# A change to a kernel

A Trainium2 kernel in Tile for eight cores. Each change is traced through the code before it is run; then its result is given, and at the end why.

## The inputs

From the reference program:

~~~python
D_MODEL = 1024
BATCH = 1
SEQ = 256
DEPTH = 2
GRID_W = 64
CTX_LEN = 256
EPS = 1e-6
GLA_HEADS = 4
GLA_DV = D_MODEL // 2 // GLA_HEADS
GLA_DK = GLA_DV // 2
GLA_RANK = 16
GLA_NORMALIZER = 16.0
GLA_CHUNK = 64
CONV_CH = D_MODEL // 2
CONV_WIDTH = 31
ATT_HEAD_DIM = 128
ATT_HEADS = D_MODEL // ATT_HEAD_DIM
ATT_KV_HEADS = max(1, ATT_HEADS // 4)
ATT_BLOCK = 128
ROPE_THETA = 10000.0
MOE_GROUPS = 4
MOE_EXPERTS_PER_GROUP = 4
MOE_EXPERTS = MOE_GROUPS * MOE_EXPERTS_PER_GROUP
MOE_TOP_K = 2
MOE_HIDDEN = D_MODEL // 2
N_EVEN = (DEPTH + 1) // 2
N_ODD = DEPTH // 2
EVEN_SPLITS = [GLA_HEADS * GLA_DK, GLA_HEADS * GLA_DK, GLA_HEADS * GLA_DV, GLA_HEADS * GLA_DV,
               GLA_RANK, GLA_RANK, CONV_CH, CONV_CH]
EVEN_IN = int(sum(EVEN_SPLITS))
EVEN_MIX = GLA_HEADS * GLA_DV + CONV_CH
ODD_IN = (ATT_HEADS + 2 * ATT_KV_HEADS) * ATT_HEAD_DIM
ODD_MIX = ATT_HEADS * ATT_HEAD_DIM
kernel_name = "hybrid_gla_conv_gqa_hmoe_dit"
~~~

The reference program's inputs, by name, type and shape, before any split over the cores:

~~~text
x: bfloat16 [1, 256, 1024]
c: bfloat16 [1, 1024]
ctx: bfloat16 [1, 256, 1024]
c_ctx: bfloat16 [1024]
ada_w: bfloat16 [2, 1024, 6144]
ada_b: bfloat16 [2, 6144]
even_w_in: bfloat16 [1, 1024, 2592]
even_dec_w_f: bfloat16 [1, 16, 256]
even_dec_b_f: bfloat16 [1, 256]
even_dec_w_b: bfloat16 [1, 16, 256]
even_dec_b_b: bfloat16 [1, 256]
even_gla_norm_g: bfloat16 [1, 128]
even_conv_w: bfloat16 [1, 31, 1, 512]
even_conv_b: bfloat16 [1, 512]
even_conv_norm_g: bfloat16 [1, 512]
even_conv_norm_b: bfloat16 [1, 512]
even_w_out: bfloat16 [1, 1024, 1024]
odd_w_in: bfloat16 [1, 1024, 1536]
odd_q_norm_g: bfloat16 [1, 128]
odd_k_norm_g: bfloat16 [1, 128]
odd_w_out: bfloat16 [1, 1024, 1024]
moe_w_group: bfloat16 [2, 1024, 4]
moe_b_group: bfloat16 [2, 4]
moe_w_router: bfloat16 [2, 1024, 4, 4]
moe_b_router: bfloat16 [2, 4, 4]
moe_w_gate: bfloat16 [2, 16, 1024, 512]
moe_w_up: bfloat16 [2, 16, 1024, 512]
moe_w_down: bfloat16 [2, 16, 512, 1024]
final_norm_g: bfloat16 [1024]
~~~

## The kernel

This version passes the check below. Parts that the changes do not touch are left out, as marked.

~~~python
from concourse import mybir
import concourse.bass as bass
import numpy as np
from contextlib import ExitStack
import ml_dtypes
G = [list(range(8))]
A = mybir.AluOpType
F = mybir.ActivationFunctionType
X = mybir.AxisListType.X
bf = mybir.dt.bfloat16
f32 = mybir.dt.float32
hf = mybir.dt.float16
ALL = ("core_a", "core_b", "hbm")
HD = ("core_a", "core_b")
EPS = 1e-6
def dump(nc, name, ap):
    pass
def input_shard_spec():
    return {
        "c": (None, ALL),
        "c_ctx": (ALL,),
        "ada_w": (None, ALL, None),
# ... lines 23 to 35 left out
    same = (i[:, None] // 64) == (i[None, :] // 64)
# ... lines 37 to 54 left out
def rope_table():
    t = np.arange(256)
    inv = 10000.0 ** (-np.arange(32) / 32.0)
    ang = np.concatenate([(t // 64)[:, None] * inv, (t % 64)[:, None] * inv], axis=1)
    cos2 = np.repeat(np.cos(ang), 2, axis=1)
    s = np.sin(ang)
    sin2 = np.stack([-s, s], axis=-1).reshape(256, 128)
    return np.concatenate([cos2, sin2], axis=1).astype(np.float32)
def kernel(tc, ins, outs):
    nc = tc.nc
    V, S, P, T = nc.vector, nc.scalar, nc.gpsimd, nc.tensor
# ... lines 66 to 68 left out
    with tc.sbuf_pool(name="sb", bufs=1) as sb, tc.psum_pool(name="ps", bufs=1) as psp, ExitStack() as stack:
        early = stack.enter_context(tc.sbuf_pool(name="early", bufs=1))
        cur = [early]
        def st(shape, dt=bf, name=None):
            return cur[0].tile(shape, dt, name=name)
        def pt_(shape, dt=bf, name=None):
            return sb.tile(shape, dt, name=name)
        def ps32(name="p"):
            return psp.tile([128, 512], f32, name=name, tag="bank", bufs=8)
        def psbf(name="pt", dt=bf):
            return psp.tile([128, 1024], dt, name=name, tag="bank", bufs=8)
        last = {"act": None, "table": None}
        def after(inst, dep, kind=mybir.DependencyClass.NoSync):
            tc.add_manual_dep(inst.ins, dep.ins.name, mybir.DependencyInfo(kind, mybir.DependencyReason.DATA), reason="order")
        def table(name):
            i = S.preload_act_table_set(name)
            if last["act"] is not None:
                after(i, last["act"])
            last["table"] = i
        def act(o, i, f, **kw):
            r = S.activation(o, i, f, **kw)
            if last["table"] is not None:
                after(r, last["table"])
            last["act"] = r
            return r
# ... lines 94 to 98 left out
        wd = pt_([128, 2, 4, 1024], name="wd")
        adaw = (ada0[:], wd[:].rearrange("p e f n -> p (e f n)")[:, 0:6144])
        xin = st([128, 4, 1024], name="xin")
        vr = st([96, 128], name="vr")
# ... lines 103 to 113 left out
        def wsl(dst, start, n, eng=None):
            return nc.sync.dma_start(out=dst, in_=win[:, bass.ds(start, n)].rearrange("(k p) n -> p k n", p=128))
# ... lines 116 to 121 left out
        for t in range(4):
            nc.sync.dma_start(out=xin[:, t], in_=ins["ctx" if t < 2 else "x"][0, 128 * (t % 2):128 * (t % 2) + 128, :])
        nc.scalar.dma_start(out=adaw[0][:, 0:2048], in_=ins["ada_w"][0, :, 0:2048])
        cw = st([32, 128], name="cw")
        nc.sync.dma_start(out=cst[:, 0:128], in_=cdram[:, 0:128])
# ... lines 127 to 141 left out
        def big(o, i, behind=None):
            d = nc.sync.dma_start(out=o, in_=i)
            if len(bulk) >= depth[0]:
                after(d, bulk[-depth[0]], mybir.DependencyClass.Sync)
            if behind is not None:
                after(d, behind, mybir.DependencyClass.Sync)
            bulk.append(d)
        def wcol(dst, start):
            big(dst, win[:, bass.ds(start, 64)].rearrange("(k p) n -> p k n", p=128))
        wcol(wv[:], 512 + 64 * pid)
        wcol(wk[:, :, 0:64], 256 + 64 * hd)
        wcol(wq[:, :, 0:64], 64 * hd)
        wcol(wrc[:, :, 2, :], 2080 + 64 * pid)
        wcol(wrc[:, :, 1, :], 1568 + 64 * pid)
        wcol(wrc[:, :, 0, :], 1024 + 64 * pid)
        depth[0] = 2
        big(adaw[0][:, 2048:4096], ins["ada_w"][0, :, 2048:4096])
        big(adaw[0][:, 4096:6144], ins["ada_w"][0, :, 4096:6144])
        for q in range(3):
            big(adaw[1][:, 2048 * q:2048 * q + 2048], ins["ada_w"][1, :, 2048 * q:2048 * q + 2048])
        fn8 = st([8, 128], name="fn8")
        nc.sync.dma_start(out=fn8[:], in_=ins["final_norm_g"][:].rearrange("(r f) -> r f", f=128))
        xo = st([64, 1024], name="xo")
        nc.sync.dma_start(out=xo[0:32, :], in_=ins["ctx"][0, bass.ds(pid * 32, 32), :])
        nc.sync.dma_start(out=xo[32:64, :], in_=ins["x"][0, bass.ds(pid * 32, 32), :])
        v4 = st([128, 3, 4], name="v4")
        nc.sync.dma_start(out=v4[:, 1, :], in_=ins["even_conv_norm_g"][0].rearrange("(q j) -> q j", j=4))
        nc.sync.dma_start(out=v4[:, 2, :], in_=ins["even_conv_norm_b"][0].rearrange("(q j) -> q j", j=4))
        for r in range(4):
            nc.sync.dma_start(out=v4[32 * r:32 * r + 32, 0, :], in_=ins["even_gla_norm_g"][0].rearrange("(q j) -> q j", j=4))
        wout = pt_([128, 2, 4, 1024], name="wout")
        for h in range(2):
            for j in range(2):
                big(wout[:, h, 2 * j:2 * j + 2], ins["even_w_out"][0].rearrange("(h q j) n -> q h j n", h=2, j=4)[:, h, 2 * j:2 * j + 2])
        rw = pt_([128, 2, 8, 20], name="rw")
        rb = pt_([1, 2, 20], name="rb")
        for l in range(2):
            nc.sync.dma_start(out=rw[:, l, :, 0:4], in_=ins["moe_w_group"][l].rearrange("(k p) n -> p k n", p=128))
            nc.sync.dma_start(out=rw[:, l, :, 4:20], in_=ins["moe_w_router"][l].rearrange("(k p) g e -> p k (g e)", p=128))
        nc.sync.dma_start(out=rb[0:1, :, 0:4], in_=ins["moe_b_group"][:, :].unsqueeze(0))
        nc.sync.dma_start(out=rb[0:1, :, 4:20], in_=ins["moe_b_router"][:, :, :].rearrange("l g e -> l (g e)").unsqueeze(0))
        def down_weights(l, wd, behind=None, part=slice(0, 4)):
            for h, e in [(h, e) for h in range(2) for e in range(2)][part]:
                big(wd[:, e, 2 * h:2 * h + 2], ins["moe_w_down"][l, e].rearrange("(k p) n -> p k n", p=128)[:, 2 * h:2 * h + 2], behind=behind)
        def moe_weights(l, mk, tiles, behind=None, part=slice(0, 8)):
            wg, wu = tiles
            for e, h, w_, nm in [(e, h, w_, nm) for e in range(2) for h in range(2) for w_, nm in ((wg, "gate"), (wu, "up"))][part]:
                ks = slice(4 * h, 4 * h + 4)
                big(w_[:, e, ks], ins["moe_w_" + nm][l, e].rearrange("(k p) n -> p k n", p=128)[:, ks], behind=behind)
        mw0 = tuple(pt_([128, 2, 8, 512], name=n_ + "0") for n_ in ("wg", "wu"))
        moe_weights(0, None, mw0, part=slice(0, 2))
        owin = pt_([128, 8, 1536], name="owin")
        ropet = nc.inline_tensor(rope_table(), name="ropet")
        rope = pt_([128, 256], f32, name="rope")
        V.memset(rope[64:96, 0:128], 1.0)
        V.memset(rope[64:96, 128:256], 0.0)
        for j in (0, 1, 3):
            nc.sync.dma_start(out=rope[32 * j:32 * j + 32, :], in_=ropet[bass.ds(pid * 32, 32), :])
        gqk0 = pt_([128, 128], name="gqk0")
        nc.sync.dma_start(out=gqk0[0:64, :], in_=ins["odd_q_norm_g"][:, :].broadcast_to([64, 128]))
        nc.sync.dma_start(out=gqk0[64:128, :], in_=ins["odd_k_norm_g"][:, :].broadcast_to([64, 128]))
        iot = pt_([128, 64], f32, name="iot")
        iotd = nc.inline_tensor(np.tile(np.arange(64, dtype=np.float32) - 1000.0, (128, 1)), name="iotd")
        nc.sync.dma_start(out=iot[:], in_=iotd[:, :])
        wup = pt_([128, 256], name="wup")
        V.memset(wup[:], 0.0)
        eps = pt_([128, 1], f32, name="eps")
        V.memset(eps[:], EPS)
        onef = pt_([1, 128], f32, name="onef")
        V.memset(onef[:], 1.0)
        sel2 = pt_([2, 64], f32, name="sel2")
        P.tensor_copy(sel2[:], cst[0:2, 896:960])
        identh = pt_([128, 128], hf, name="identh")
        V.tensor_copy(identh[:], ident)
        def tt(o, a, b, op, eng=None):
            return (eng or V).tensor_tensor(o, a, b, op)
        def rstd_from(dst, src, scale):
            act(dst, src, F.Ln, scale=scale, bias=eps[0:dst.shape[0], :])
            act(dst, dst, F.Exp, scale=-0.5)
        def log_sigmoid(o, i, tmp, behind=None):
            r = act(tmp, i, F.Abs)
            if behind is not None:
                after(r, behind)
            act(tmp, tmp, F.Exp, scale=-1.0)
            act(tmp, tmp, F.Ln, bias=1.0)
            return V.scalar_tensor_tensor(o, i, 0.0, tmp, A.min, A.subtract)
        def sigmoid(o, i, behind=None):
            log_sigmoid(o, i, o, behind)
            act(o, o, F.Exp)
        def collective(dst, srcs, kind, pat, dsts=None, **kw):
            with tc.collective(replica_groups=G, shared_outs=[dst], sems=1) as cc:
                (r,) = cc.sems
                inc = 0
                for d, s_ in zip(dsts or [dst], srcs):
                    inc += cc.remote_dma_broadcast_einops(d, s_, remote_sem=r, **{kind: pat}, **kw)
                cc.wait_inc(r, inc, acquire=[dst])
        def warm(n, behind=None):
            p = ps32()
            for i in range(n):
                m = T.matmul(p[:, 0:256], lhsT=wup[:, 0:128], rhs=wup[:], start=True, stop=True)
                if behind is not None and i == 0:
                    after(m, behind)
            return m
        th = st([128, 2], f32, name="th")
        act(th[:], c_sb[:], F.Exp, scale=-1.0)
        sc_ = st([128, 2], hf, name="silc")
        V.tensor_scalar(th[:], th[:], 1.0, None, A.add)
        V.reciprocal(th[:], th[:])
        tt(sc_[:], th[:], c_sb[:], A.mult)
        vrT = pt_([128, 96], f32, name="vrT")
        adab = vrT[:]
        def adabias():
            pv = psbf()
            T.transpose(pv[:, 0:96], vr[:], ident[0:96, 0:96])
            bias_copy.append(V.tensor_copy(vrT[:], pv[:, 0:96]))
        sent, bias_copy, m0r = [], [], []
        def mod_part(pieces, name):
# ... lines 259 to 261 left out
            for l, a, b in pieces:
                for q in range(a, b):
                    T.matmul(pm[:, 2 * j:2 * j + 2], lhsT=adaw[l][:, 128 * q:128 * q + 128], rhs=sc_[:], start=True, stop=True)
                    j += 1
            ms = st([128, 2 * n], f32, name=name + "s")
            sent.append(V.tensor_copy(ms[:], pm[:, 0:2 * n]))
            mg = st([128, 8, 2 * n], f32, name=name + "g")
            collective(mg[:], [ms[:]], "repeat", "R p f -> S p R f")
            adabias()
            mr = pt_([128, n, 2], f32, name=name)
            m0r.append(V.tensor_reduce(mr[:].rearrange("p n c -> p (n c)"), mg[:].rearrange("p r f -> p f r"), X, A.add))
            j = 0
            for l, a, b in pieces:
                tt(mr[:, j:j + b - a, :], mr[:, j:j + b - a, :], adab[:, 48 * l + a:48 * l + b].unsqueeze(2).broadcast_to([128, b - a, 2]), A.add)
                j += b - a
            return mr
        m0 = mod_part([(0, 0, 16)], "m0")
        m0l = V.tensor_scalar(m0[:, 8:16, :], m0[:, 8:16, :], 1.0, None, A.add)
        ss = st([128, 4], f32, name="ss")
        h0 = st([128, 8, 512], hf, name="h0")
# ... lines 282 to 300 left out
        wzT = st([32, 8, 128], name="wzT")
        S.copy(wzT[:].rearrange("p k f -> p (k f)"), pz[0:32, :])
        pv2 = psbf()
        taps = T.transpose(pv2[:, 0:32], cw[:], ident[0:32, 0:32])
# ... lines 305 to 311 left out
        def diags(n, eng):
            for _ in range(n):
                if eng is P:
                    diagd[1] -= 1
                t = diagd[1] if eng is P else diagd[0]
                if eng is V:
                    diagd[0] += 1
                d_ = eng.tensor_scalar(diag[:, t, :], ident, cwT[:, t:t + 1], None, A.mult)
                if eng is V:
                    after(d_, m0l)
# ... lines 322 to 326 left out
        def wdec(w2):
            pw = ps32()
            for k in range(4):
                m_ = T.matmul(pw[:, 128 * k:128 * k + 128], lhsT=wzT[:, 4 * w2 + k, :], rhs=dwb[:], start=True, stop=True)
                if w2 == 0 and k == 0:
                    after(m_, h0l[0])
            after((S.copy, V.tensor_copy)[w2](wvz[:, 4 * w2:4 * w2 + 4, 64:192], pw[:].rearrange("p (k f) -> p k f", k=4)), m0l)
        h0l = [None]
        def h0t(ks, h):
            b_ = psbf(dt=hf)
            for j, k in enumerate(ks):
                for t in range(2):
                    h0l[0] = T.transpose(b_[:, 256 * j + 128 * t:256 * j + 128 * t + 128], xn[:, 2 * h + t, 128 * k:128 * k + 128], identh[:])
            for j, k in enumerate(ks):
                c = slice(256 * j, 256 * j + 256)
                if h == 0:
                    act(h0[:, k, 0:256], b_[:, c], F.Identity, scale=m0[:, 8 + k, 0:1], bias=m0[:, k, 0:1])
                else:
                    V.tensor_scalar(h0[:, k, 256:512], b_[:, c], m0[:, 8 + k, 1:2], m0[:, k, 1:2], A.mult, A.add)
        KG = (range(0, 2), range(2, 5), range(5, 8))
        h0t(KG[0], 0)
# ... lines 348 to 360 left out
        for k, t in [(k, t) for k in range(8) for t in range(4)]:
            T.matmul(pvz[t // 2][:, t % 2, :], lhsT=h0[:, k, 128 * t:128 * t + 128], rhs=wvz[:, k, :], start=(k == 0 and t % 2 == 0), stop=False, skip_group_check=True)
            if k == 7:
                T.matmul(pvz[t // 2][:, t % 2, 64:192], lhsT=ones[0:1, :], rhs=decb[:], start=False, stop=True, skip_group_check=True)
        for h in range(2):
            V.tensor_copy(vt[:, 2 * h:2 * h + 2, :], pvz[h][:, :, 0:64])
        def chan(w):
            pp = ps32()
            for k in range(8):
                mi = T.matmul(pp[0:64, 0:256], lhsT=wrc[:, k, w, :], rhs=h0[:, k, 0:256], start=(k == 0), stop=(k == 7))
                if w == 2 and k == 0:
                    after(mi, taps)
                T.matmul(pp[64:128, 0:256], lhsT=wrc[:, k, w, :], rhs=h0[:, k, 256:512], start=(k == 0), stop=(k == 7))
            return pp
# ... lines 375 to 380 left out
        for h in range(2):
            a_ = az[:, 256 * h:256 * h + 256]
            a3 = a_.rearrange("p (t f) -> p t f", t=2)
            act(a3, pvz[h][:, :, 64:192], F.Abs)
            act(a_, a_, F.Exp, scale=-1.0)
            azl = act(a_, a_, F.Ln, bias=1.0)
            V.scalar_tensor_tensor(la[:, 2 * h:2 * h + 2, :], pvz[h][:, :, 64:192], 0.0, a3, A.min, A.subtract)
        pA = ps32()
        for t in range(4):
            T.matmul(pA[0:64, 128 * t:128 * t + 128], lhsT=la[:, t, 0:64], rhs=mskf, start=True, stop=True)
            T.matmul(pA[64:128, 128 * t:128 * t + 128], lhsT=la[:, t, 64:128], rhs=mskb, start=True, stop=True)
        pL = ps32()
        for t in range(4):
# ... lines 394 to 404 left out
        def qproj(ks):
            for k in ks:
                T.matmul(pq[:], lhsT=wq[:, k, :], rhs=h0[:, k, :], start=(k == 0), stop=(k == 7))
# ... lines 408 to 422 left out
        for t in range(4):
            for h in range(2):
                rr = slice(64 * h, 64 * h + 64)
                T.matmul(pU[h][:, 64 * t:64 * t + 64], lhsT=ktt[rr, t, :], rhs=vt[rr, t, :], start=True, stop=True)
        Us = zsb[:].rearrange("p t (h f) -> p (t h) f", h=2)
        for h in range(2):
# ... lines 429 to 431 left out
            for t in range(4):
                c = 2 * t + h
                s_ = 3 - c if c < 4 else 11 - c
                S.copy(Us[64:128, s_, :], pu[64:128, t, :])
        Ts = az[:].rearrange("p (s f) -> p s f", s=8)
        Ss = st([128, 8, 64], name="Ss")
# ... lines 438 to 441 left out
        for s_ in range(7):
            S.copy(Ss[0:64, s_ + 1, :], Ts[0:64, s_, :])
            ssl = P.tensor_copy(Ss[64:128, bo[s_ + 1], :], Ts[64:128, s_, :])
            if s_ < 6:
                V.scalar_tensor_tensor(Ts[:, s_ + 1, :], Ts[:, s_, :], eL[:, s_:s_ + 1], Us[:, s_ + 1, :], A.mult, A.add)
        patf, patb = ps32(), ps32()
        for t in range(4):
            c = slice(128 * t, 128 * t + 128)
            T.matmul(patf[:, c], lhsT=kt[0:64, c], rhs=qt[0:64, c], start=True, stop=True)
            T.matmul(patb[:, c], lhsT=kt[64:128, c], rhs=qt[64:128, c], start=True, stop=True)
        atf = st([128, 4, 128], hf, name="atf")
        atb = st([128, 4, 128], hf, name="atb")
        P.memset(atf[:], 0.0)
        P.memset(atb[:], 0.0)
        imsk = st([128, 2, 128], mybir.dt.uint16, name="imsk")
        after(V.tensor_copy(imsk[:].rearrange("p a b -> p (a b)"), cst[:, 128:384]), m0l)
        V.copy_predicated(atf[:], imsk[:, 0:1, :].broadcast_to([128, 4, 128]), patf[:].rearrange("p (t f) -> p t f", t=4))
        V.copy_predicated(atb[:], imsk[:, 1:2, :].broadcast_to([128, 4, 128]), patb[:].rearrange("p (t f) -> p t f", t=4))
        sg = st([128, 256], f32, name="sg")
        u = st([128, 286], hf, name="u")
        P.memset(u[:, 0:15], 0.0)
        P.memset(u[:, 271:286], 0.0)
        sigmoid(sg[:], pcg[:, 0:256], azl)
        tt(u[:, 15:271], pca[:, 0:256], sg[:], A.mult)
        tt(qs[:], qt[:].rearrange("p (c t) -> p c t", c=8), eL[:, 8:16].unsqueeze(2).broadcast_to(C8), A.mult)
        pr_ = chan(0)
        pc = ps32()
        def taps_of(ts):
            for t in ts:
                r_ = T.matmul(pc[:, 0:256], lhsT=diag[:, t, :], rhs=u[:, t:t + 256], start=(t == 0), stop=(t == 30))
            return r_
        cl = taps_of(range(14))
        po = ps32()
        PO = [(r, i, slice(64 * r, 64 * r + 64), slice(128 * i, 128 * i + 128), 2 * r + i) for r in range(2) for i in range(2)]
        for r, i, rr, c, t in PO:
            m_ = T.matmul(po[rr, c], lhsT=vt[:, t, :], rhs=atf[:, t, :], start=(i == 0), stop=False, skip_group_check=True)
            if t == 0:
                after(m_, cl)
            T.matmul(po[rr, c], lhsT=vt[:, t, :], rhs=atb[:, t, :], start=False, stop=False, skip_group_check=True)
        rsil = st([128, 256], f32, name="rsil")
        rg = st([128, 8, 32], hf, name="rg")
        sigmoid(rsil[:], pr_[:, 0:256])
        tt(rg[:].rearrange("p s t -> p (s t)"), pr_[:, 0:256], rsil[:], A.mult)
        taps_of(range(14, 31))
        cv = st([128, 8, 32], hf, name="cv")
        act(cv[:].rearrange("p s t -> p (s t)"), pc[:, 0:256], F.Identity, bias=convb)
        rgo, cvo, oo = (pt_([128, 4, 64], hf, name=n_) for n_ in ("rgo", "cvo", "oo"))
        def to_owner(cc, q_, d_, src):
            return sum(cc.remote_dma_broadcast_einops(d_[:, :, 32 * h:32 * h + 32], src[64 * h:64 * h + 64], remote_sem=cc.sems[q_],
                       rearrange="R (p j) S f -> S (R p) j f", sizes={"j": 4}, strict_dest=False) for h in range(2))
        for r, i, rr, c, t in PO:
            for h in range(2):
                ch = 2 * t + h
                T.matmul(po[rr, 128 * i + 64 * h:128 * i + 64 * h + 64], lhsT=Ss[:, ch, :], rhs=qs[:, ch, :], start=False, stop=(h == 1), skip_group_check=True)
        osb = st([128, 8, 32], hf, name="osb")
        V.tensor_copy(osb[:].rearrange("p s t -> p (s t)"), po[:, 0:256])
        dump(nc, "osb", osb[:])
        pmm = ps32()
        for j_ in range(80):
            l_, q_ = (j_ + 16) // 48, (j_ + 16) % 48
            T.matmul(pmm[:, 2 * j_:2 * j_ + 2], lhsT=adaw[l_][:, 128 * q_:128 * q_ + 128], rhs=sc_[:], start=True, stop=True)
        msm = st([128, 160], f32, name="msm")
        S.copy(msm[:], pmm[:, 0:160])
        mg = st([128, 8, 160], f32, name="mg")
        with tc.collective(replica_groups=G, shared_outs=[rgo[:], cvo[:], oo[:], mg[:]], sems=4) as cc:
            i1, i0, i2 = to_owner(cc, 1, rgo, rg), to_owner(cc, 0, cvo, cv), to_owner(cc, 2, oo, osb)
            i3 = cc.remote_dma_broadcast_einops(mg[:], msm[:], remote_sem=cc.sems[3], repeat="R p f -> S p R f")
            cc.wait_inc(cc.sems[0], i0, acquire=[cvo[:]])
            cc.wait_inc(cc.sems[1], i1, acquire=[rgo[:]])
            cc.wait_inc(cc.sems[2], i2, acquire=[oo[:]])
            cc.wait_inc(cc.sems[3], i3, acquire=[mg[:]])
        xT = pt_([128, 8, 64], f32, name="xT")
        pt = psbf()
        for k in range(8):
            T.transpose(pt[:, 64 * k:64 * k + 64], xo[:, 128 * k:128 * k + 128], ident[0:64, 0:64])
        xtc = S.copy(xT[:].rearrange("p k t -> p (k t)"), pt[:, 0:512])
        N4 = [128, 4, 64]
        v4f = pt_([128, 3, 4], f32, name="v4f")
        after(S.copy(v4f[:], v4[:]), xtc)
        glag, cng, cnb = v4f[:, 0, :], v4f[:, 1, :], v4f[:, 2, :]
        csq = st(N4, name="csq")
        tt(csq[:], cvo[:], cvo[:], A.mult)
        pcs = ps32()
        for j in range(4):
            T.matmul(pcs[:, 0:64], lhsT=ones, rhs=cvo[:, j, :], start=(j == 0), stop=(j == 3))
        for j in range(4):
            csl = T.matmul(pcs[:, 64:128], lhsT=ones, rhs=csq[:, j, :], start=(j == 0), stop=(j == 3))
        rgg = st(N4, hf, name="rgg")
        tt(rgg[:], rgo[:], glag.unsqueeze(2).broadcast_to(N4), A.mult)
        dump(nc, "oo", oo[:])
        def bc32(a):
            return a.unsqueeze(3).broadcast_to([128, a.shape[1], a.shape[2], 32])
        def v4d(a):
            return a.rearrange("p k (c t) -> p k c t", t=32)
        def shift_rows(sh, l, name, behind=None):
            n = 32 * sh.shape[2]
            rwf = pt_([128, 8, 20], f32, name=name + "rw")
            after(P.tensor_copy(rwf[:], rw[:, l]), ssl)
            rbf = pt_([1, 20], f32, name=name + "rb")
            after(P.tensor_copy(rbf[:], rb[:, l, :]), ssl)
            pl = ps32()
            C = n // 32
            for k in range(8):
                m_ = T.matmul(pl[0:C, 0:20], lhsT=sh[:, k, :], rhs=rwf[:, k, :], start=(k == 0), stop=False)
                if k == 0 and behind is not None:
                    after(m_, behind)
            T.matmul(pl[0:C, 0:20], lhsT=onef[:, 0:C], rhs=rbf[:], start=False, stop=True)
            l2 = pt_([C, 20], f32, name=name + "l2")
            S.copy(l2[:], pl[0:C, 0:20])
            T.matmul(pl[0:n, 32:52], lhsT=sel2[0:C, 0:n], rhs=l2[:], start=True, stop=True)
            base = pt_([n, 20], f32, name=name + "base")
            V.tensor_copy(base[:], pl[0:n, 32:52])
            sh16 = st([128, 8, n], bf, name=name + "sh")
            P.tensor_copy(v4d(sh16[:]), bc32(sh))
            psh = psbf()
            for k in range(8):
                m_ = T.transpose(psh[0:n, 128 * k:128 * k + 128], sh16[:, k, :], ident)
                if k == 0 and behind is not None:
                    after(m_, behind)
            shr = pt_([n, 1024], bf, name=name + "sr")
            S.copy(shr[:, 0:512], psh[0:n, 0:512])
            V.tensor_copy(shr[:, 512:1024], psh[0:n, 512:1024])
            return shr, rwf, base
        mix = pt_([128, 2, 4, 64], hf, name="mix")
        mu = st([128, 64], hf, name="mu")
        V.tensor_scalar(mu[:], pcs[:, 0:64], 1.0 / 512, None, A.mult)
        mu2 = st([128, 64], f32, name="mu2")
        tt(mu2[:], mu[:], mu[:], A.mult)
        var = st([128, 64], f32, name="var")
        vari = V.scalar_tensor_tensor(var[:], pcs[:, 64:128], 1.0 / 512, mu2[:], A.mult, A.subtract)
        mm = pt_([128, 80, 2], f32, name="mm")
        landed_mods = [None]
        def mods(a_, b_, plus, behind):
            r = V.tensor_reduce(mm[:, a_:b_].rearrange("p n c -> p (n c)"), mg[:, :, 2 * a_:2 * b_].rearrange("p r f -> p f r"), X, A.add)
            if behind is not None:
                after(r, behind)
            landed_mods[0] = r
            l_ = tt(mm[:, a_:b_], mm[:, a_:b_], adab[:, 16 + a_:16 + b_].unsqueeze(2).broadcast_to([128, b_ - a_, 2]), A.add)
            for q in plus:
                l_ = V.tensor_scalar(mm[:, 8 * q:8 * q + 8, :], mm[:, 8 * q:8 * q + 8, :], 1.0, None, A.add)
            return l_
        lrs = st([128, 64], hf, name="lrs")
        act(var[:], var[:], F.Ln, bias=eps[:])
        act(lrs[:], var[:], F.Exp, scale=-0.5)
        t2 = st(N4, hf, name="t2")
        t2c = st(N4, hf, name="t2c")
        tt(t2[:], cvo[:], mu[:].unsqueeze(1).broadcast_to(N4), A.subtract)
        after(tt(t2[:], t2[:], lrs[:].unsqueeze(1).broadcast_to(N4), A.mult), mods(0, 24, (2,), vari))
        moe_weights(0, None, mw0, landed_mods[0], slice(2, 8))
        for j in range(4):
            V.tensor_scalar(t2[:, j, :], t2[:, j, :], cng[:, j:j + 1], cnb[:, j:j + 1], A.mult, A.add)
        V.tensor_scalar(t2c[:], t2[:], -40.0, None, A.max)
        t3 = st(N4, f32, name="t3")
        t4 = st(N4, hf, name="t4")
        act(t3[:], t2c[:], F.Exp, scale=-1.0)
        act(t3[:], t3[:], F.Ln, bias=1.0)
        act(t4[:], t3[:], F.Exp, scale=-1.0)
        tt(mix[:, 1], t2[:], t4[:], A.mult)
        osq = st(N4, name="osq")
        tt(osq[:], oo[:], oo[:], A.mult)
        pss = ps32()
        for j in range(4):
            T.matmul(pss[:, 0:64], lhsT=b32, rhs=osq[:, j, :], start=(j == 0), stop=(j == 3))
        ors = st([128, 64], hf, name="ors")
        orl = st([128, 64], f32, name="orl")
        act(orl[:], pss[:, 0:64], F.Ln, scale=1.0 / 128, bias=eps[:])
        act(ors[:], orl[:], F.Exp, scale=-0.5)
        t1 = st(N4, hf, name="t1")
        tt(t1[:], oo[:], rgg[:], A.mult)
        tt(mix[:, 0], t1[:], ors[:].unsqueeze(1).broadcast_to(N4), A.mult)
        g1, sh2, sc2, g2, sh1b, sc1b, g1b, sh2b, sc2b, g2b = (mm[:, 8 * i:8 * i + 8, :] for i in range(10))
        sr0 = shift_rows(sh2, 0, "s0")
        pouts = []
        for q in range(2):
            pouts.append((4 * q, 4 * q + 4, ps32()))
        for m_ in (0, 1):
            for k0, _, pout in pouts:
                for d in range(4):
                    for i in range(4):
                        T.matmul(pout[:, 64 * d:64 * d + 64], lhsT=wout[:, m_, i, 128 * (k0 + d):128 * (k0 + d) + 128], rhs=mix[:, m_, i, :],
                                 start=(m_ == 0 and d == 0 and i == 0), stop=(m_ == 1 and i == 3), skip_group_check=True)
        def owin_load(k, behind):
            big(owin[:, k:k + 2], ins["odd_w_in"][0].rearrange("(k p) n -> p k n", p=128)[:, k:k + 2], behind=behind)
        pouts = [(a_, b_, p_[:, 0:256]) for a_, b_, p_ in pouts]
        x1l = [None]
        def add_mod(xold, parts, g, sc, name, bf_=True):
            n = xold.shape[2]
            xn_ = pt_([128, 8, n], f32, name=name + "x")
            am = pt_([128, 8, n], f32, name=name + "a")
            if bf_:
                amb = pt_([128, 8, n], bf, name=name + "ab")
            sq = pt_([128, 8, n], bf, name=name + "q")
            for k0, k1, y in parts:
                ks = slice(k0, k1)
                tt(v4d(xn_[:, ks]), y.rearrange("p (k c t) -> p k c t", k=k1 - k0, t=32), bc32(g[:, ks]), A.mult)
                tt(xn_[:, ks], xn_[:, ks], xold[:, ks], A.add)
                act(sq[:, ks], xn_[:, ks], F.Square)
            for k0, k1, y in parts:
                ks = slice(k0, k1)
                if sc is not None:
                    x1l[0] = tt(v4d(am[:, ks]), v4d(xn_[:, ks]), bc32(sc[:, ks]), A.mult)
                    if bf_:
                        S.copy(amb[:, ks], am[:, ks])
                else:
                    tt(am[:, ks], xn_[:, ks], fng[:, ks].unsqueeze(2).broadcast_to([128, k1 - k0, n]), A.mult)
# ... lines 647 to 651 left out
            for k in range(8):
                m_ = T.matmul(pm[:, 0:n], lhsT=ones, rhs=sq[:, k, :], start=(k == 0), stop=(k == 7))
            if sc is not None:
                warm(8, m_)
            r = pt_([128, n], f32, name=name + "r")
            rstd_from(r[:], pm[:, 0:n], 1.0 / 1024)
            return xn_, am, sq, r
        def modulated(am, r, sh, dt, name):
            n = am.shape[2]
            o = st([128, 8, n], dt, name=name)
            for q in range(2):
                ks = slice(4 * q, 4 * q + 4)
                tt(am[:, ks], am[:, ks], r[:].unsqueeze(1).broadcast_to([128, 4, n]), A.mult)
                if len(sh.shape) == 3 and sh.shape[2] == n:
                    tt(o[:, ks], am[:, ks], sh[:, ks], A.add)
                else:
                    tt(v4d(o[:, ks]), v4d(am[:, ks]), bc32(sh[:, ks]), A.add)
            return o
        summed = [None]
        def moe(am, sq, amb, shr, mw, name, late_loads=None, ahead=None):
# ... lines 672 to 674 left out
            J = n // 16
# ... lines 676 to 689 left out
            lg = sm([20], "lg")
            V.scalar_tensor_tensor(lg[:], pl[0:n, 0:20], rt[:], base[:], A.mult, A.add)
            ngm = sm([1], "gm")
            V.tensor_reduce(ngm[:], lg[:, 0:4], X, A.max, negate=True)
            ge, gs = sm([4], "ge"), sm([1], "gs")
            act(ge[:], lg[:, 0:4], F.Exp, bias=ngm[:], accum_out=gs[:])
            pen = sm([4], "pen")
            V.tensor_scalar(pen[:], lg[:, 0:4], ngm[:], 0.0, A.add, A.is_lt)
            el = sm([4, 4], "el")
            V.scalar_tensor_tensor(el[:], pen[:].unsqueeze(2).broadcast_to([n, 4, 4]), -1e30, lg[:, 4:20].rearrange("p (g e) -> p g e", g=4), A.mult, A.add)
            elf = el[:].rearrange("p g e -> p (g e)")
            top = sm([8], "top")
# ... lines 702 to 706 left out
            act(ex[:], elf, F.Exp, bias=nt0[:])
            hri = V.scalar_tensor_tensor(hr[:, 0:512], pth[0][0:n, 0:512], rt[:], shh[:, 0:512], A.mult, A.add)
            V.scalar_tensor_tensor(c1[:], elf, top[:, 1:2], ex[:], A.is_ge, A.mult, accum_out=es[:])
            V.reciprocal(es[:], es[:])
            ci = V.tensor_scalar(c2[:], c1[:], es[:], gs[:], A.mult, A.mult)
            after(hri, nti)
            after(tt(hr[:, 512:1024], hr[:, 512:1024], shh[:, 512:1024], A.add), ci)
            halls = [st([128, J, 512], name=name + "ha%d" % q) for q in range(2)]
            call = st([128, J, 2], name=name + "ca")
            with tc.collective(replica_groups=G, shared_outs=[call[:]] + [h_[:] for h_ in halls], sems=3) as cc:
                i2 = cc.remote_dma_broadcast_einops(call[:], c2[:].rearrange("p (s e) -> p s e", s=8), remote_sem=cc.sems[2],
                                                    rearrange="R (j p) S e -> S (R p) j e", sizes={"j": J}, strict_dest=False)
                i1 = [cc.remote_dma_broadcast_einops(halls[q][:], hr[:, 512 * q:512 * q + 512], remote_sem=cc.sems[q], repeat="R (j p) f -> S (R p) j f",
                                                     sizes={"j": J}, strict_dest=False) for q in range(2)]
                cc.wait_inc(cc.sems[2], i2, acquire=[call[:]])
                for q in range(2):
                    cc.wait_inc(cc.sems[q], i1[q], acquire=[halls[q][:]])
            if ahead is not None:
                ahead(ci)
# ... lines 726 to 732 left out
            prk = ps32()
            T.matmul(prk[:, 64:64 + 2 * J], lhsT=ones, rhs=msk[:].rearrange("p j e -> p (j e)"), start=True, stop=True)
            prki = T.matmul(prk[:, 0:2 * J], lhsT=rkm, rhs=msk[:].rearrange("p j e -> p (j e)"), start=True, stop=True)
            rk = st([128, J, 2], f32, name=name + "rk")
            V.tensor_copy(rk[:].rearrange("p j e -> p (j e)"), prk[:, 0:2 * J])
# ... lines 738 to 744 left out
            PS = [128, J, 2, 64]
# ... lines 746 to 751 left out
            for q in range(2):
                for j in range(J):
                    pg = ps32()
                    for k in range(4):
                        T.matmul(pg[:, 128 * k:128 * k + 128], lhsT=halls[q][:, j, 128 * k:128 * k + 128], rhs=pj[:, j].rearrange("p e s -> p (e s)"), start=True, stop=True)
                    pgus.append(pg)
                    src = pg[:].rearrange("p (k e s) -> p k e s", k=4, e=2)
                    (V.tensor_copy if c % 2 else S.copy)(xg[:, 4 * q:4 * q + 4, :, j, :], src)
                    c += 1
            pw = ps32()
            for j in range(J):
                for e in range(2):
                    T.matmul(pw[64 * e:64 * e + 64, j:j + 1], lhsT=pj[:, j, e, :], rhs=wts[:, j, e:e + 1], start=True, stop=True)
            ws = st([128, J], f32, name=name + "ws")
            V.tensor_copy(ws[:], pw[:, 0:J])
# ... lines 767 to 771 left out
            NS = J * 64
            pgus = pgus[-3:]
            shp = []
            for e in range(2):
                cnt = nc.values_load(mosti[:, e:e + 1], engines=[mybir.EngineType.PE], min_val=1, max_val=64)
                reg = T.shape_register(e)
                shp.append((reg, T.move_shape([reg], [[(1, cnt), (64, J)]])))
            hT = st([128, 2, 4, NS], name=name + "hT")
            for e in range(2):
                for f in range(4):
                    pgu = pgus[(4 * e + f) % 3]
                    for w_, o in ((wg, 0), (wu, NS)):
                        for k in range(8):
                            m_ = T.matmul(pgu[:, o:o + NS].shape_from_register(shp[e][0]), lhsT=w_[:, e, k, 128 * f:128 * f + 128],
                                          rhs=xg[:, k, e].rearrange("p j s -> p (j s)").shape_from_register(shp[e][0]), start=(k == 0), stop=(k == 7))
                            after(m_, shp[e][1])
                    sg_ = cur[0].tile([128, NS], f32, name=name + "sg", tag="sg" + name, bufs=2)
                    act(sg_[:], pgu[:, 0:NS], F.Silu)
# ... lines 790 to 805 left out
            for q in range(2):
                for j in range(J):
                    pz = ps32()
                    for k in range(4):
                        T.matmul(pz[:, 128 * k:128 * k + 128], lhsT=ysl[:, j, 512 * q + 128 * k:512 * q + 128 * k + 128], rhs=pjT[:, j, :], start=True, stop=True)
                    src = pz[:].rearrange("p (k s t) -> p k s t", k=4, s=8)
                    if c % 2:
                        V.tensor_copy(ysv[:, 4 * q:4 * q + 4, :, j, :], src)
                    else:
                        S.copy(ysv[:, 4 * q:4 * q + 4, :, j, :], src)
                    c += 1
            pjx = pj[:].rearrange("p j e s -> p j (e s)")
            rkx = st([128, J, 2], f32, name=name + "rx")
            sgx = sg_
            def more(base, W):
                G_ = 64 // W
                B = J // G_
                pv_ = pjx.rearrange("p j (e g s) -> p j e g s", e=2, g=G_)
                N_ = J * W
# ... lines 825 to 829 left out
                for j in range(J):
                    for q in range(2):
                        pg = ps32()
                        for k in range(4):
                            T.matmul(pg[:, 2 * W * k:2 * W * k + 2 * W], lhsT=halls[q][:, j, 128 * k:128 * k + 128], rhs=pv_[:, j, :, j % G_, :], start=True, stop=True)
                        V.tensor_copy(xgx[:, 4 * q:4 * q + 4, :, j, :], pg[:, 0:8 * W].rearrange("p (k e s) -> p k e s", k=4, e=2))
                pw = ps32()
# ... lines 837 to 853 left out
                for b in range(B):
# ... lines 855 to 861 left out
                    for k in range(8):
                        pz = ps32()
                        T.matmul(pz[:, 0:n_], lhsT=ysl[:, b, 128 * k:128 * k + 128], rhs=pjT[:, G_ * b:G_ * b + G_].rearrange("p j t -> p (j t)"), start=True, stop=True)
                        yk = ysv[:, k, :, G_ * b:G_ * b + G_, :]
                        tt(yk, yk, pz[:, 0:n_].rearrange("p (j s t) -> p s j t", j=G_, s=8), A.add)
            nmost = nc.values_load(mosti[:, 2:3], engines=[mybir.EngineType.PE, mybir.EngineType.DVE, mybir.EngineType.Activation], min_val=0, max_val=128)
            W0 = 64 // J
            with tc.If(nmost > 64):
                more(64, W0)
                with tc.If(nmost > 64 + W0):
                    more(64 + W0, 64 if J == 4 else W0)
            warm(6)
            yrs = [st([128, 8, 4, n], name=name + "yr%d" % q) for q in range(2)]
            with tc.collective(replica_groups=G, shared_outs=[y_[:] for y_ in yrs], sems=2) as cc:
                incs = [cc.remote_dma_broadcast_einops(yrs[q][:], ys[:, :, 4 * q:4 * q + 4, :], remote_sem=cc.sems[q], rearrange="R p S k f -> S p R k f") for q in range(2)]
                for q in range(2):
                    cc.wait_inc(cc.sems[q], incs[q], acquire=[yrs[q][:]])
            parts = []
            for q in range(2):
                pys = ps32()
                for r_ in range(8):
                    summed[0] = T.matmul(pys[:, 0:4 * n], lhsT=ident, rhs=yrs[q][:, r_].rearrange("p k f -> p (k f)"), start=(r_ == 0), stop=(r_ == 7))
                parts.append((4 * q, 4 * q + 4, pys[:, 0:4 * n]))
            return parts
        x1, am1, sq1, r1 = add_mod(xT[:], pouts, g1, sc2, "x1")
# ... lines 887 to 897 left out
        def loads1(landed):
            down_weights(0, wd, landed)
            for k in (0, 2, 4, 6):
                owin_load(k, landed)
            for k in range(0, 8, 2):
                big(owout[:, k:k + 2], ins["odd_w_out"][0].rearrange("(k p) n -> p k n", p=128)[:, k:k + 2])
        def scoped(nm, fn):
            with tc.sbuf_pool(name=nm, bufs=1, reuse_waits="tile") as p:
                cur[0] = p
                r = fn()
            cur[0] = late
            return r
        lat = slice(1, 2)
        sr1 = []
        def moe0():
            parts = moe(am1, sq1, r1, sr0, mw0, "e", late_loads=loads1, ahead=lambda c_: sr1.extend(shift_rows(sh2b[:, :, lat], 1, "s1", c_)))
            return add_mod(x1[:], parts, g2, sc1b, "x2", False)
        x2, am2_, sq2, r2 = scoped("moe0", moe0)
        moe_weights(1, None, mw1, summed[0], slice(0, 4))
        dump(nc, "x2", x2[:])
        def attention():
            h1 = modulated(am2_, r2, sh1b, hf, "h1")
            pab = [ps32(), ps32()]
            for q in range(2):
                for k in range(8):
                    for c, toks, col in ((0, slice(32, 64), 0), (32, slice(32, 64), 512), (64, slice(0, 32), 1024), (96, slice(32, 64), 1024)):
                        T.matmul(pab[q][c:c + 32, 0:256], lhsT=h1[:, k, toks], rhs=owin[:, k, col + 256 * q:col + 256 * q + 256], start=(k == 0), stop=(k == 7), tile_position=(0, c))
            gqk = st([128, 128], f32, name="gqk")
# ... lines 926 to 969 left out
            with tc.collective(replica_groups=G, shared_outs=[vall[:], kall[:]], sems=2) as cc:
                ra, rb_ = cc.sems
                i2 = cc.remote_dma_broadcast_einops(kall[:], kT[:], remote_sem=rb_, repeat="R p k f -> S p R k f")
                i1 = cc.remote_dma_broadcast_einops(vall[:], vsend[64:128], remote_sem=ra, repeat="R (j p) f -> S (R p) j f", sizes={"j": 4}, strict_dest=False)
                cc.wait_inc(rb_, i2, acquire=[kall[:]])
                cc.wait_inc(ra, i1, acquire=[vall[:]])
            oT = st([128, 8, 32], hf, name="oT")
            psc = [ps32(), ps32()]
# ... lines 978 to 1013 left out
        def moe1():
# ... lines 1015 to 1027 left out
            with tc.collective(replica_groups=G, shared_outs=[f_[:] for f_ in falls], sems=2) as cc:
                incs = [cc.remote_dma_broadcast_einops(falls[q][:], fo[q][:], remote_sem=cc.sems[q], repeat="R p f -> S p R f") for q in range(2)]
                for q in range(2):
                    cc.wait_inc(cc.sems[q], incs[q], acquire=[falls[q][:]])
            for q in range(2):
                nc.sync.dma_start(out=ov[:, :, 512 * q:512 * q + 512], in_=falls[q][:])
        scoped("moe1", moe1)
~~~

## The check

Each version is built for the chip and then run in the instruction-level simulator with its race detector on. The run must end, and the outputs must be finite and agree with the reference within bounds. A version can fail by a data race, a semaphore race, a deadlock, NaN or inf, wrong values, a read of memory that it has not written, or a refusal by the build. The simulator fills memory that was never written with NaN and refuses most reads of bytes that still belong to an earlier tile. Tile gives a tile its slot at its first write; tiles of one tag take their slots in the order in which the code first writes them, while other ready work may be reordered; a deadlock over slots is found when the kernel is built.

## Change 1, to the kernel above

~~~diff
--- before.py
+++ after.py
@@ -189,7 +189,7 @@
                 ks = slice(4 * h, 4 * h + 4)
                 big(w_[:, e, ks], ins["moe_w_" + nm][l, e].rearrange("(k p) n -> p k n", p=128)[:, ks], behind=behind)
         mw0 = tuple(pt_([128, 2, 8, 512], name=n_ + "0") for n_ in ("wg", "wu"))
-        moe_weights(0, None, mw0, part=slice(0, 2))
+        moe_weights(0, None, mw0, part=slice(0, 1))
         owin = pt_([128, 8, 1536], name="owin")
         ropet = nc.inline_tensor(rope_table(), name="ropet")
         rope = pt_([128, 256], f32, name="rope")
@@ -496,20 +496,23 @@
         osb = st([128, 8, 32], hf, name="osb")
         V.tensor_copy(osb[:].rearrange("p s t -> p (s t)"), po[:, 0:256])
         dump(nc, "osb", osb[:])
-        pmm = ps32()
-        for j_ in range(80):
-            l_, q_ = (j_ + 16) // 48, (j_ + 16) % 48
-            T.matmul(pmm[:, 2 * j_:2 * j_ + 2], lhsT=adaw[l_][:, 128 * q_:128 * q_ + 128], rhs=sc_[:], start=True, stop=True)
-        msm = st([128, 160], f32, name="msm")
-        S.copy(msm[:], pmm[:, 0:160])
-        mg = st([128, 8, 160], f32, name="mg")
-        with tc.collective(replica_groups=G, shared_outs=[rgo[:], cvo[:], oo[:], mg[:]], sems=4) as cc:
+        mparts = []
+        for a_, b_ in ((0, 24), (24, 80)):
+            pmm = ps32()
+            for j_ in range(a_, b_):
+                l_, q_ = (j_ + 16) // 48, (j_ + 16) % 48
+                T.matmul(pmm[:, 2 * (j_ - a_):2 * (j_ - a_) + 2], lhsT=adaw[l_][:, 128 * q_:128 * q_ + 128], rhs=sc_[:], start=True, stop=True)
+            msm = st([128, 2 * (b_ - a_)], f32, name="msm")
+            S.copy(msm[:], pmm[:, 0:2 * (b_ - a_)])
+            mparts.append((msm, st([128, 8, 2 * (b_ - a_)], f32, name="mg")))
+        with tc.collective(replica_groups=G, shared_outs=[rgo[:], cvo[:], oo[:]] + [g_[:] for _, g_ in mparts], sems=5) as cc:
             i1, i0, i2 = to_owner(cc, 1, rgo, rg), to_owner(cc, 0, cvo, cv), to_owner(cc, 2, oo, osb)
-            i3 = cc.remote_dma_broadcast_einops(mg[:], msm[:], remote_sem=cc.sems[3], repeat="R p f -> S p R f")
+            i3 = [cc.remote_dma_broadcast_einops(g_[:], m_[:], remote_sem=cc.sems[3 + q_], repeat="R p f -> S p R f") for q_, (m_, g_) in enumerate(mparts)]
             cc.wait_inc(cc.sems[0], i0, acquire=[cvo[:]])
             cc.wait_inc(cc.sems[1], i1, acquire=[rgo[:]])
             cc.wait_inc(cc.sems[2], i2, acquire=[oo[:]])
-            cc.wait_inc(cc.sems[3], i3, acquire=[mg[:]])
+            for q_, (_, g_) in enumerate(mparts):
+                cc.wait_inc(cc.sems[3 + q_], i3[q_], acquire=[g_[:]])
         xT = pt_([128, 8, 64], f32, name="xT")
         pt = psbf()
         for k in range(8):
@@ -520,7 +523,7 @@
         after(S.copy(v4f[:], v4[:]), xtc)
         glag, cng, cnb = v4f[:, 0, :], v4f[:, 1, :], v4f[:, 2, :]
         csq = st(N4, name="csq")
-        tt(csq[:], cvo[:], cvo[:], A.mult)
+        csqi = tt(csq[:], cvo[:], cvo[:], A.mult)
         pcs = ps32()
         for j in range(4):
             T.matmul(pcs[:, 0:64], lhsT=ones, rhs=cvo[:, j, :], start=(j == 0), stop=(j == 3))
@@ -572,7 +575,7 @@
         mm = pt_([128, 80, 2], f32, name="mm")
         landed_mods = [None]
         def mods(a_, b_, plus, behind):
-            r = V.tensor_reduce(mm[:, a_:b_].rearrange("p n c -> p (n c)"), mg[:, :, 2 * a_:2 * b_].rearrange("p r f -> p f r"), X, A.add)
+            r = V.tensor_reduce(mm[:, a_:b_].rearrange("p n c -> p (n c)"), mparts[a_ > 0][1][:].rearrange("p r f -> p f r"), X, A.add)
             if behind is not None:
                 after(r, behind)
             landed_mods[0] = r
@@ -587,7 +590,7 @@
         t2c = st(N4, hf, name="t2c")
         tt(t2[:], cvo[:], mu[:].unsqueeze(1).broadcast_to(N4), A.subtract)
         after(tt(t2[:], t2[:], lrs[:].unsqueeze(1).broadcast_to(N4), A.mult), mods(0, 24, (2,), vari))
-        moe_weights(0, None, mw0, landed_mods[0], slice(2, 8))
+        moe_weights(0, None, mw0, csqi, slice(1, 8))
         for j in range(4):
             V.tensor_scalar(t2[:, j, :], t2[:, j, :], cng[:, j:j + 1], cnb[:, j:j + 1], A.mult, A.add)
         V.tensor_scalar(t2c[:], t2[:], -40.0, None, A.max)
~~~

### Trace

1. The hunks, in order.
 - Hunk 1: `moe_weights(0, None, mw0, part=slice(0, 1))` loads one early piece of the layer-0 gate/up weights instead of two. It touches `mw0`, the `bulk` list and the SP queue.
 - Hunk 2: the single `pmm`, `msm`, `mg` become a two-trip loop over (0, 24) and (24, 80). It touches two "bank" slots of PSUM, two `msm` and two `mg` tiles from `st`, and a collective that goes from 4 semaphores to 5.
 - Hunk 3: the multiply that writes `csq` gets the name `csqi`.
 - Hunk 4: `mods` reads `mparts[a_ > 0][1]` whole instead of a slice of `mg`.
 - Hunk 5: the late weight pieces go from `slice(2, 8)` behind `landed_mods[0]` to `slice(1, 8)` behind `csqi`.

2. Hunk 1 with hunk 5: is each piece loaded exactly once? The list comprehension makes 2·2·2 = 8 entries. Index 0 is (e 0, h 0, gate), index 1 is (0, 0, up), index 7 is (1, 1, up). The early call takes 0 and the late call takes 1 to 7, so all eight are loaded once. Index 1 was early and is now traced later, still before `moe(am1, ...)`, which is called inside `moe0`. The bytes are all written before their readers are traced.

3. Could `csqi` hold the SP queue for ever? `big` adds Sync edges from `bulk[-2]` and from `csqi`. `csqi` needs `cvo`, which arrives by `cc.wait_inc(cc.sems[0], i0, acquire=[cvo[:]])`. The inputs of that collective, `cv`, `rg`, `osb` and the modulation partials, come from loads traced earlier: the `adaw` pieces, the convolution weights and so on. None needs pieces 1 to 7. The edge adds no cycle; `csqi` is traced before hunk 5 and the name exists there.

4. Hunk 2, the loop by hand.
 - Trip 1: a_ = 0, b_ = 24. j_ = 0 gives l_ = 16 // 48 = 0, q_ = 16, columns 0:2. j_ = 12 gives q_ = 28, columns 24:26. j_ = 23 gives q_ = 39, columns 46:48.
 - Trip 2: a_ = 24, b_ = 80. j_ = 24 gives l_ 0, q_ 40, columns 0:2. j_ = 32 gives l_ 1, q_ 0, columns 16:18. j_ = 79 gives 95 // 48 = 1, q_ 47, columns 110:112.
 The copies take 0:48 and 0:112, which are just the columns written. Each fits a 512-column bank.

5. Does `start=True` on every matmul in one bank destroy earlier columns? By the Trainium skill's PSUM page, the first-matmul flag clears status bits over the bank and not data. Each column pair here is one complete product with no later accumulation, so the earlier values stay.

6. Is the second `pmm` a bank problem? It comes from `tag="bank", bufs=8`. The first `pmm` is finished once `S.copy(msm[:], ...)` of trip 1 has read it, and that copy depends on nothing later than trip 1 except its own destination slot. That destination slot belongs to the first `msm`, which is new. The banks close.

7. Now the SBUF tiles. `st` is `return cur[0].tile(shape, dt, name=name)`: no `tag` and no `bufs`. `cur[0]` at this point is `early` as far as the printed lines go, opened with `bufs=1`. Trip 1 asks for `name="msm"` with [128, 48] and `name="mg"` with [128, 8, 48]. Trip 2 asks for the same names with [128, 112] and [128, 8, 112]. Are these one tag or two?

8. A tile with no tag takes the name as its tag, since tiles made in a loop under one name share `bufs` slots sized to the largest. Inside `st` there is no assigned variable to take a name from, so the passed `name` is what distinguishes tiles. The rest of the kernel agrees: `name=name + "ha%d" % q`, `name=name + "yr%d" % q`, `name=n_ + "0"` for the wg/wu pair, and in `mod_part` `name + "s"`, `name + "g"`. Where sharing is wanted, it is written out: `tag="sg" + name, bufs=2`. So both `msm` tiles share one slot of 112·4 = 448 bytes, and both `mg` tiles share one slot of 8·112·4 = 3584 bytes per partition.

9. Follow the `msm` slot. Trip 1's `S.copy(msm[:], pmm[:, 0:48])` is the first write and takes the slot. Trip 2's `S.copy(msm[:], pmm[:, 0:112])` is the first write of the second tile and needs the first one released. A release depends on every accessor of the tile. The last accessor of the first `msm` is the broadcast `cc.remote_dma_broadcast_einops(g_[:], m_[:], ...)` with q_ = 0, inside the collective.
 That broadcast could free the slot only if it can run while the second `msm` is not yet written. The collective also sends the second `msm`, with q_ = 1. If it is scheduled as one unit, it needs the second `msm` written, which needs the first released, which needs the collective: a cycle. If its sends are scheduled singly, `msm` alone could resolve.

10. Follow the `mg` slot, which does not rest on that alternative as lightly. `shared_outs=[rgo[:], cvo[:], oo[:]] + [g_[:] for _, g_ in mparts]` names both `mg` tiles as outputs of one collective. The first `mg` is read by `mods(0, 24, (2,), vari)`, traced after the `with` block closes. That reduction is behind `vari`, whose chain runs `cvo` → `csq` → `pcs` → `mu` → `var`, so behind the same collective's `wait_inc` on `cc.sems[0]`, and its own data comes by `cc.wait_inc(cc.sems[3], i3[0], acquire=[g_[:]])`.
 The second `mg` gets the slot only after that reduction has read the first. But the second `mg` must hold its slot for the same collective to deliver into it. Thus the collective waits for the reduction and the reduction waits for the collective. Both tiles must be alive at once and the tag has one slot. Nothing printed breaks the cycle, and it lies in the build's slot allocation, before any data moves.

11. Could it instead surface as overwritten data? That would need the second `mg` to take the slot while the first still has a reader. Slot allocation waits for the release, so it becomes a wait and not a silent overlay.

12. The remaining places, briefly. Semaphores: `sems=5` gives indices 0 to 4; `3 + q_` is 3 and 4, each with its own send and its own wait count `i3[q_]`. No wait can be met by another's increments.

13. Hunk 4: for a_ = 0, `mparts[0][1]` is [128, 8, 48], rearranged to [128, 48, 8] and reduced to 48 values, matching `mm[:, 0:24]` with 24·2 = 48. For any later call the index is 1 with 112 values, which matches only (24, 80). That call is not printed, so whether its range is (24, 80) is not settled. The reduction is fp32 in SBUF on VectorE, as before.

14. Weighing. The loads, matmul indices, PSUM columns and semaphores close. The first fault met is two simultaneously live `mg` tiles (and `msm` tiles) under one name in a `bufs=1` pool, with both needed by a single collective. The one reservation is that the defaulting of a tag to the passed name is read from the naming in this kernel. An unseen second `mods` range ranks below it. The forecast is a slot deadlock found when the kernel is built.

Verdict before the run: it deadlocks (chance of passing: 8 in 100).

### Result

The version deadlocked.

~~~text
concourse.bass_interp.DeadlockException: Deadlock detected!
Tile mg_770 (needed by I-771, InstRemoteDMABroadcastHostgenTriggerAnt from kernel.py::508) is waiting for a slot of tag 'mg' (without tag= or offset=, a tile's tag is its name) of pool 'early' (bufs=1); all of that tag's slots are held by mg_710.
Tile msm_768 (needed by I-769, InstTensorCopy from kernel.py::506) is waiting for a slot of tag 'msm' (without tag= or offset=, a tile's tag is its name) of pool 'early' (bufs=1); all of that tag's slots are held by msm_708.
If the tiles on a line above must be live at the same time, raise bufs= for their tag or give some of them another tag.
Core 0, ins I-773, InstRemoteDMABroadcastHostgenTriggerAnt from kernel.py::490 deadlocked waiting for instruction I-771, InstRemoteDMABroadcastHostgenTriggerAnt from kernel.py::508 to complete in instruction I-773
Core 0, ins I-774, InstRemoteDMABroadcastHostgenTriggerAnt from kernel.py::490 deadlocked waiting for instruction I-771, InstRemoteDMABroadcastHostgenTriggerAnt from kernel.py::508 to complete in instruction I-774
Core 0, ins I-774, InstRemoteDMABroadcastHostgenTriggerAnt from kernel.py::490 deadlocked waiting for instruction I-773, InstRemoteDMABroadcastHostgenTriggerAnt from kernel.py::490 to start in instruction I-774
Core 0, ins I-775, InstRemoteDMABroadcastHostgenTriggerAnt from kernel.py::490 deadlocked waiting for instruction I-774, InstRemoteDMABroadcastHostgenTriggerAnt from kernel.py::490 to start in instruction I-775
~~~

## Trying a fix

Steps 7 to 10 found this. mg_770 and msm_768 are the second trip's tiles; mg_710 and msm_708 are the first trip's and hold the only slot of tags 'mg' and 'msm' in pool 'early' (bufs=1), while one collective, whose send is I-771, needs both of each.

~~~diff
--- before.py
+++ after.py
@@ -503,7 +503,7 @@
                 l_, q_ = (j_ + 16) // 48, (j_ + 16) % 48
                 T.matmul(pmm[:, 2 * (j_ - a_):2 * (j_ - a_) + 2], lhsT=adaw[l_][:, 128 * q_:128 * q_ + 128], rhs=sc_[:], start=True, stop=True)
-            msm = st([128, 2 * (b_ - a_)], f32, name="msm")
+            msm = st([128, 2 * (b_ - a_)], f32, name="msm%d" % a_)
             S.copy(msm[:], pmm[:, 0:2 * (b_ - a_)])
-            mparts.append((msm, st([128, 8, 2 * (b_ - a_)], f32, name="mg")))
+            mparts.append((msm, st([128, 8, 2 * (b_ - a_)], f32, name="mg%d" % a_)))
         with tc.collective(replica_groups=G, shared_outs=[rgo[:], cvo[:], oo[:]] + [g_[:] for _, g_ in mparts], sems=5) as cc:
             i1, i0, i2 = to_owner(cc, 1, rgo, rg), to_owner(cc, 0, cvo, cv), to_owner(cc, 2, oo, osb)
~~~

The names msm0, msm24, mg0 and mg24 give four tags, so both pairs can live at once. Per partition they take 192 + 448 + 1536 + 3584 = 5760 bytes, as much as the old 640 + 5120, so space should hold. The names m0g and m0s do not clash. What remains open is the later call of mods, which likely asks for (24, 80), and whether the earlier weight loads behind csqi meet a wait that the deadlock hid. Chance of passing: 85 in 100.

The patched version passed the check.

The run confirms that separate tags free the build; it was not run on a chip. The patch cures the fault and gives up no part of the change. "whose send is I-771" is false: line 508 is `with tc.collective(...)`, which opens the collective ahead of its sends. Hunk 1, the collective's fifth semaphore and hunks 4 and 5 passed only together. That `mods` is later called with (24, 80) was a guess at left-out lines.

## Why change 1 failed

The message states the deciding rule: "without tag= or offset=, a tile's tag is its name". The helper `st` passes neither, so a fixed name inside a loop gives one slot in a `bufs=1` pool. The original kernel was protected because it made one `msm` and one `mg`, and `mods` read slices of that single tile.

On a chip. The build stops while the instructions are being ordered, so no program exists and nothing reaches a chip.

The trace in hindsight. Steps 8 to 10 decided it, and they hold: name as tag, one slot, two `mg` tiles needed by one collective.

The tag rule that step 14 held in reserve is confirmed by the message. Step 9's alternative, that separately scheduled sends might free `msm`, stays open for `msm` alone, since no run tried it; the message lists both tags as stuck. Step 13's doubt about the unprinted later `mods` range is settled for the check by the patched version, which keeps that hunk. Step 3 rested partly on left-out loads; the patched version, which keeps the edge behind `csqi`, ran to the end.

To carry over. When a change moves a tile into a loop through a helper that passes a fixed name, no tag and no `bufs`, check whether all trips' tiles must be live at once, as when one collective receives them all, and compare that count with the pool's `bufs`.
